# A change to a kernel

A Trainium2 kernel in Tile. Each change is traced through the code before it is run; then its result is given, and at the end why.

## The inputs

From the reference program:

~~~python
D_MODEL = 1024
BATCH = 1
SEQ = 512
DEPTH = 2
GRID_W = 64
CTX_LEN = 256
EPS = 1e-6
ATT_HEADS = 8
ATT_KV_HEADS = 2
ATT_HEAD_DIM = 64
ATT_WINDOW = 128
ATT_BLOCK = 128
ROPE_THETA = 10000.0
ML_HEADS = 4
ML_HEAD_DIM = 128
ML_CHUNK = 128
HY_WIDTH = 512
HY_ORDER = 2
HY_EMB_BANDS = 16
HY_EMB_DIM = 1 + 2 * HY_EMB_BANDS
HY_FILTER_WIDTH = 64
HY_SHORT = 3
HY_DECAY_TARGET = 1e-2
HY_DECAY_FAST = 0.3
HY_DECAY_SLOW = 1.5
D_FF = 2816
FFN_CONV = 3
ATT_Q = ATT_HEADS * ATT_HEAD_DIM
ATT_KV = ATT_KV_HEADS * ATT_HEAD_DIM
ML_W = ML_HEADS * ML_HEAD_DIM
ML_GATES = 2 * 2 * ML_HEADS
N_BRANCH = 3
BRANCH_W = 512
IN_SIZES = (ATT_Q, ATT_KV, ATT_KV, ML_W, ML_W, ML_W, ML_W, ML_GATES, 3 * HY_WIDTH, N_BRANCH * D_MODEL)
IN_WIDTH = sum(IN_SIZES)
IN_OFFSETS = tuple(int(o) for o in np.cumsum(IN_SIZES)[:-1])
kernel_name = 'hybrid_attn_mlstm_hyena_dit'
F32 = jnp.float32
_drawn_inputs = setup_inputs
def setup_inputs(seed: int = 0) -> dict:
    key = jax.random.key(seed)
    kit = iter(jax.random.split(key, 40))
    D = D_MODEL
    def nrm(shape, scale):
        return jax.random.normal(next(kit), shape, F32) * scale
    i_b = nrm((DEPTH, 2, ML_HEADS), 0.1)
    f_b = jnp.linspace(3.0, 6.0, ML_HEADS, dtype=F32) + nrm((DEPTH, 2, ML_HEADS), 0.1)
    return {
        'x': nrm((BATCH, SEQ, D), 1.0),
        'c': nrm((BATCH, D), 1.0),
        'ctx': nrm((BATCH, CTX_LEN, D), 1.0),
        'c_ctx': nrm((D,), 1.0),
        'ada_w': nrm((DEPTH, D, 6 * D), 0.5 * D ** -0.5),
        'ada_b': nrm((DEPTH, 6 * D), 0.02),
        'norm1_g': 1.0 + nrm((DEPTH, D), 0.05),
        'norm2_g': 1.0 + nrm((DEPTH, D), 0.05),
        'w_in': nrm((DEPTH, D, IN_WIDTH), D ** -0.5),
        'att_sink': nrm((DEPTH, ATT_HEADS), 0.5),
        'ml_gate_b': jnp.stack([i_b, f_b], axis=2),
        'ml_norm_g': 1.0 + nrm((DEPTH, ML_W), 0.05),
        'hy_short_w': nrm((DEPTH, HY_SHORT, 3 * HY_WIDTH), HY_SHORT ** -0.5),
        'hy_short_b': nrm((DEPTH, 3 * HY_WIDTH), 0.02),
        'hy_w1': nrm((DEPTH, HY_EMB_DIM, HY_FILTER_WIDTH), HY_EMB_DIM ** -0.5),
        'hy_b1': nrm((DEPTH, HY_FILTER_WIDTH), 0.02),
        'hy_w2': nrm((DEPTH, HY_FILTER_WIDTH, HY_FILTER_WIDTH), HY_FILTER_WIDTH ** -0.5),
        'hy_b2': nrm((DEPTH, HY_FILTER_WIDTH), 0.02),
        'hy_w3': nrm((DEPTH, HY_FILTER_WIDTH, HY_ORDER * 2 * HY_WIDTH), HY_FILTER_WIDTH ** -0.5),
        'hy_freq': 1.0 + nrm((DEPTH, 2, HY_FILTER_WIDTH), 0.1),
        'hy_skip': nrm((DEPTH, HY_ORDER, HY_WIDTH), 0.5),
        'w_branch': nrm((DEPTH, N_BRANCH, BRANCH_W, D), BRANCH_W ** -0.5),
        'w_out': nrm((DEPTH, D, D), D ** -0.5),
        'w_up': nrm((DEPTH, D, 2 * D_FF), D ** -0.5),
        'ffn_conv_w': nrm((DEPTH, FFN_CONV, 2 * D_FF), FFN_CONV ** -0.5),
        'ffn_conv_b': nrm((DEPTH, 2 * D_FF), 0.02),
        'w_down': nrm((DEPTH, D_FF, D), D_FF ** -0.5),
        'final_g': 1.0 + nrm((D,), 0.05),
    }
def setup_inputs(seed=0):
    import zlib
    import numpy as np
    out = dict(_drawn_inputs(seed))
    spreads = {}
    factors = {'norm1_g': 3.406,
     'norm2_g': 2.707,
     'att_sink': 64.0,
     'ml_norm_g': 8.0,
     'hy_short_b': 8.0,
     'hy_b1': 8.0,
     'hy_b2': 8.0,
     'hy_freq': 8.0,
     'ffn_conv_b': 7.388}
    for name, (base, spread) in spreads.items():
        noise = np.random.default_rng([zlib.crc32(name.encode()), seed]).standard_normal(out[name].shape)
        drawn = base * np.exp(spread * noise) if base else spread * noise
        out[name] = __import__('jax').numpy.asarray(drawn.astype(out[name].dtype))
    for name, factor in factors.items():
        out[name] = (out[name] * factor).astype(out[name].dtype)
    return out
~~~

## The kernel

This version passes the check below. Parts that the changes do not touch are left out, as marked.

~~~python
import math
from contextlib import ExitStack
import numpy as np
import concourse.bass as bass
import concourse.tile as tile
from concourse import mybir
from concourse._compat import with_exitstack
from concourse.masks import make_identity
F32 = mybir.dt.float32
F32R = mybir.dt.float32r
BF16 = mybir.dt.bfloat16
AF = mybir.ActivationFunctionType
ALU = mybir.AluOpType
AX = mybir.AxisListType
PSUM = bass.MemoryType.PSUM
DRAM = bass.MemoryType.DRAM
P = 128
D = 1024
KD = 8
SEQ = 512
CTX = 256
DEPTH = 2
NT = SEQ + CTX
DFF = 2816
NFF = 22
EPS = 1e-6
HYW = 512
M_ATT = 0
M_MG = 6
M_MK = 7
M_MV = 11
M_MQ = 15
M_MO = 19
M_HY = 23
M_GATE = 35
M_UP = 59
M_OUT = 103
N_M = 111
SV = {}
# ... lines 40 to 46 left out
NSV = _o
def _hi_lo(a):
    a = np.asarray(a, np.float64).astype(np.float32)
    m, e = np.frexp(a)
    h = np.ldexp(np.rint(m * 4096.0) / 4096.0, e).astype(np.float32)
    return np.stack([h, (a - h).astype(np.float32)])
def _ptile(a):
    n, w = a.shape
    return a.reshape(n // P, P, w).transpose(1, 0, 2)
def _dft(L):
    H = L // 2
# ... lines 58 to 69 left out
def _filter_consts(L, tau):
    f = np.float32
    t = np.arange(L, dtype=f)
    t_norm = t / f(max(L - 1, 1))
    w = (2.0 * math.pi * t.astype(np.float64) / L).astype(f)
    bands = np.linspace(1e-4, 15, 16).astype(f)
    wb = (w[:, None] * bands).astype(f)
    z = np.concatenate([t_norm[:, None], np.cos(wb).astype(f), -np.sin(wb).astype(f)], axis=-1)
    zt = np.ascontiguousarray(z.T[:, tau])
    deltas = np.abs(np.linspace(math.log(1e-2) / 1.5, math.log(1e-2) / 0.3, HYW)).astype(f)
    dec = np.exp((-t_norm[:, None] * deltas).astype(f)).astype(f)[tau]
    return zt, np.ascontiguousarray(dec.reshape(L // P, P, HYW))
def _rope_consts():
    rows = SEQ // 64
    row = np.repeat(np.arange(rows, dtype=np.float32), 64)
    col = np.tile(np.arange(64, dtype=np.float32), rows)
    inv = (10000.0 ** (-np.arange(16, dtype=np.float64) / 16)).astype(np.float32)
    ang = np.concatenate([row[:, None] * inv, col[:, None] * inv], axis=-1).astype(np.float32)
    cs = np.tile(np.cos(ang).T, (4, 1)).astype(np.float32)
    sn = np.tile(np.sin(ang).T, (4, 1)).astype(np.float32)
    sn[0:32] *= -1.0
    sn[64:96] *= -1.0
    return cs, sn
# ... lines 93 to 105 left out
def _att_order():
    o = []
    for g in range(4):
        o += list(range(g * 64, g * 64 + 64)) + list(range((4 + g) * 64, (4 + g) * 64 + 64))
    return np.array(o)
def _mtiles(w):
    k, n = w.shape
    return w.reshape(k // P, P, n // P, P).transpose(2, 1, 0, 3).reshape(n // P, P, (k // P) * P)
# ... lines 114 to 152 left out
        def chan(v):
            return v.reshape(-1, P).T
        def chan3(v, n):
            return v.reshape(3, n, P).transpose(2, 1, 0).reshape(P, 3 * n)
# ... lines 157 to 161 left out
        def v64(v, w=pad64):
            return np.concatenate([v, w])[:, None]
# ... lines 164 to 180 left out
    def __init__(self, lat, ctx):
        self.lat, self.ctx = lat, ctx
    def __getitem__(self, key):
        p, c = key
        return self.lat[p, c] if c.start < SEQ else self.ctx[p, c.start - SEQ:c.stop - SEQ]
class Lane:
    def __init__(self, rate, gens):
        self.rate, self.gens, self.credit, self.steps = rate, list(gens), 0.0, 0
    def step(self):
        while self.gens:
            try:
                c = next(self.gens[0])
                self.steps += 1
                return c
            except StopIteration:
                self.gens.pop(0)
        return None
class Prog:
    NG1 = (18, 13)
    NG2 = (18, 16)
    RATE = ({'filt': 1.72, 'ada': 1.362, 'mlg': 0.55, 'att': 1.16, 'ml': 1.258, 'hy': 1.09}, {'filt': 0.389, 'ada': 0.512, 'mlg': 0.7, 'att': 0.84, 'ml': 1.75, 'hy': 1.15})
    SIZES = {'A0': (18, 23), 'A1': (8, 38), 'mix': (20, 19), 'E': (16, 28), 'ffn0': (20, 21), 'ffn1': (28, 0)}
    BOUNDS = ((0, 2, 4, 6, 8, 10, 12, 14, 16, 18, 22), (0, 4, 8, 12, 16, 20, 22))
    FILL = (6.0, 6.0, 6.0)
    SQP = ((), (0, 1, 2, 3, 4, 5, 6, 7))
    AHEAD = 50
    EARLY = True
    KEEP = (4, 2)
    MID = (3, 1)
    TAKE = 50
    FADDS = 7
    WB = (4, 3)
    FINP = (1, 4)
    NTAIL = 3
    ADDS = 6
    ZDVE = True
    VERBOSE = False
    def __init__(self, tc, es, aps, dbg=None):
        self.tc, self.nc, self.a, self.dbg = tc, tc.nc, aps, dbg or {}
        nc = self.nc
        self.n = 0
        self.lanes, self.deferred, self.late = [], [], []
        pool = lambda name, bufs, **k: es.enter_context(tc.tile_pool(name=name, bufs=bufs, **k))
        self.cp = pool("const", 1)
        self.wp = pool("weights", 2)
        self.hp = pool("hl", 16)
        self.dp = pool("dram", 1, space=DRAM)
        self.pg = pool("psg", 3, space=PSUM)
        c = self.cp
        a = aps
        self.cv = c.tile([P, 16], F32, name="cv")
        nc.sync.dma_start(self.cv, a["cv"])
        self.ident = c.tile([P, P], F32, name="ident")
        make_identity(nc, self.ident)
        self.identb = c.tile([P, P], BF16, name="identb")
        nc.vector.tensor_copy(self.identb, self.ident)
        self.nident = c.tile([P, 64], F32R, name="nident")
        for h in (0, 64):
            nc.vector.tensor_scalar(self.nident[h:h + 64, :], self.ident[h:h + 64, h:h + 64], -1.0, None, op0=ALU.mult)
        self.ones = c.tile([P, P], F32, name="ones")
        nc.vector.memset(self.ones, 1.0)
        self.eps = c.tile([P, 1], F32, name="eps")
        nc.vector.memset(self.eps, EPS)
        self.sv = [c.tile([P, NSV], F32, name=f"sv{l}") for l in range(DEPTH)]
        self.fg = c.tile([P, KD], F32, name="fg")
        self.maskb = c.tile([P, 2, P], BF16, name="maskb")
        self.mod = [c.tile([P, 48, 2], F32, name=f"mod{l}") for l in range(DEPTH)]
        self.A = {(l, i): c.tile([P, KD, 2], F32, name=f"A{l}{i}") for l in range(DEPTH) for i in (1, 2)}
        self.sil = c.tile([P, KD, 32], F32, name="sil")
        self.silb = c.tile([P, 2, D], F32, name="silb")
        self.g_dram, self.feat = {}, {}
    def load_consts(self):
        nc, a = self.nc, self.a
        nc.gpsimd.dma_start(self.sv[1], a["sv"][1])
        nc.gpsimd.dma_start(self.fg, a["fg"])
        nc.gpsimd.dma_start(self.maskb, a["masks"])
    def svs(self, l, name, i=0, w=1):
        o = SV[name][0] + i
        return self.sv[l][:, o:o + w]
    def uid(self, s):
        self.n += 1
        return f"{s}_{self.n}"
    def T(self, s="t", shape=None, dt=F32):
        return self.mp.tile(shape or [P, NT], dt, tag="T", name=self.uid(s), bufs=self.nT)
    def H(self, s="h", shape=None, dt=F32):
        if not self.nH:
            return self.T(s, shape or [P, 512], dt)
        return self.mp.tile(shape or [P, 512], dt, tag="H", name=self.uid(s), bufs=self.nH)
    def HL(self, s="hl"):
        return self.hp.tile([P, NT], F32R, tag="HL", name=self.uid(s), bufs=16)
    def M(self, s="pm"):
        return self.pm.tile([P, 512], F32, tag="m", name=self.uid(s), bufs=self.nM)
    def G(self, s="pg"):
        return self.pg.tile([P, 512], F32, tag="g", name=self.uid(s), bufs=3)
    def psum(self, n):
        self.nM = n
        return self.tc.tile_pool(name=self.uid("psm"), bufs=n, space=PSUM)
    def dump(self, name, ap, idx=None):
        if name in self.dbg:
            d = self.dbg[name]
            self.nc.sync.dma_start(d if idx is None else d[idx], ap)
    def split(self, h, l, src, pool=False):
        nc = self.nc
        nc.scalar.copy(h, src)
        (nc.gpsimd if pool else nc.vector).tensor_tensor(l, src, h.bitcast(F32), op=ALU.subtract)
    def spawn(self, rate, *gens, stays=False):
        lane = Lane(rate, gens)
        lane.stays = stays
        lane.t0 = self.clock
        lane.name = gens[0].__name__
        lane.cost = 0.0
        self.lanes.append(lane)
        return lane
    clock = 0.0
    def tick(self, us):
        self.clock += us
        for lane in self.lanes:
            lane.credit += us * lane.rate
            while lane.credit > 0 and lane.gens:
                c = lane.step()
                if c is None:
                    break
# ... lines 303 to 309 left out
    def fill(self, n):
        for _ in range(n):
            next(self.spare, None)
    def finish(self, what=""):
        left = 0.0
        while any(what == "all" or not x.stays for x in self.lanes):
            for lane in self.lanes:
                if what == "all" or not lane.stays:
                    c = lane.step()
                    left += c or 0.0
            self.lanes = [x for x in self.lanes if x.gens]
        if self.VERBOSE:
            print(what, "left over", round(left, 1), "at", round(self.clock))
    def raw(self, src, n=1024):
        raw = self.wp.tile([P, 1024], F32, tag="wr", name=self.uid("wr"), bufs=self.WB[0])
        self.nc.sync.dma_start(raw[:, :n], src)
        return raw
    def weight(self, src, n=1024, raw=None, ahead=None):
        raw = self.raw(src, n) if raw is None else raw
        wh = self.wp.tile([P, 1024], F32R, tag="wh", name=self.uid("wh"), bufs=self.WB[1])
        wl = self.wp.tile([P, 1024], F32R, tag="wl", name=self.uid("wl"), bufs=self.WB[1])
        with self.tc.high_priority(self.AHEAD if ahead is None else ahead):
            self.split(wh[:, :n], wl[:, :n], raw[:, :n])
        return wh, wl
    def kstep(self, ps, w, ks, xh, xl, lo, hi, first, last):
        wh, wl = w
        for i, (a, b) in enumerate(((wh, xh), (wh, xl), (wl, xh))):
            self.nc.tensor.matmul(ps[:, :hi - lo], a[:, ks], b[:, lo:hi], start=(first and i == 0), stop=(last and i == 2))
    def gemm_part(self, w, off, xh, xl, lo, hi, other=False):
        ps = self.M() if other else self.G()
        nk = len(xh)
        for k in range(nk):
            self.kstep(ps, w, slice(off + k * P, off + k * P + P), xh[k], xl[k], lo, hi, k == 0, k == nk - 1)
            self.tick(3 * max(0.109, (hi - lo) * 0.422e-3))
        return lo, hi, ps
    def gemm(self, w, off, xh, xl, parts):
        for lo, hi, _ in parts:
            yield self.gemm_part(w, off, xh, xl, lo, hi)
    def proj(self, l, m, parts):
        w = self.weight(self.a["wA"][l, m])
        return list(self.gemm(w, 0, self.hlh, self.hll, parts))
    def proj_first(self, l, ms, parts, mid=None):
        ws = [self.weight(self.a["wA"][l, m]) for m in ms]
# ... lines 353 to 356 left out
        for i, (lo, hi, _) in enumerate(parts):
            if i and mid is None:
                self.run_deferred()
            pss = [ps[:, lo:hi] for ps in one] if joint else [self.G() if i == 0 else self.M() for _ in ms]
            for group in ((0,), (1,), (2,)) if i else ((0, 1, 2),):
                for k in range(KD):
                    for j in group:
                        self.kstep(pss[j], ws[j], slice(k * P, k * P + P), self.hlh[k], self.hll[k], lo, hi, k == 0, k == KD - 1)
                    self.tick(3 * len(group) * max(0.109, (hi - lo) * 0.422e-3))
                    if i == 0 and k == mid:
                        self.run_deferred()
            for o, ps in zip(outs, pss):
# ... lines 369 to 371 left out
    def run_deferred(self):
        for f in self.deferred:
            f()
        for rate, *gens in self.late:
            self.spawn(rate, *gens)
        self.deferred, self.late = [], []
    def parts(self, l, ctx=None):
        ctx = l < DEPTH - 1 if ctx is None else ctx
        return [(0, SEQ, 0), (SEQ, NT, 1)] if ctx else [(0, SEQ, 0)]
    def fine_parts(self, l):
        return self.parts(l) if l < DEPTH - 1 else [(0, 256, 0), (256, SEQ, 0)]
    def ada_prepare(self):
        nc = self.nc
        t = self.cp.tile([P, 16], F32, name="silt")
        nc.scalar.activation(t, self.cv, AF.Tanh, scale=0.5)
        nc.vector.scalar_tensor_tensor(t, t, 1.0, self.cv, op0=ALU.add, op1=ALU.mult)
        nc.vector.memset(self.sil, 0.0)
        for j in range(2):
            nc.vector.tensor_scalar(self.sil[:, :, j], t[:, j * 8:j * 8 + 8], 0.5, None, op0=ALU.mult)
    def ada_load(self, b, tiles):
        parts, k = [], 0
        for t in tiles:
            n = t.shape[1] // 512
            o = (k % 2) * 512
            self.nc.sync.dma_start(t, self.a["adaw"][b, k // 2, :, o:o + n * 512])
            parts += [t[:, i * 512:i * 512 + 512] for i in range(n)]
            k += n
        return parts
    def ada_products(self, aw):
        ps = self.M("adap")
        for k in range(KD):
            g = k % 4
            self.nc.tensor.matmul(ps[32 * g:32 * g + 32, :], self.sil[:, k, :], aw[k], start=(k < 4), stop=(k >= 4))
        return ps
    def ada_take(self, l, b, ps):
        nc = self.nc
        ev = self.H("adae")
        nc.scalar.copy(ev, ps)
        p2 = self.M("adaq")
        for c in range(4):
            nc.tensor.transpose(p2[:, c * P:(c + 1) * P], ev[:, c * P:(c + 1) * P], self.ident)
        m = self.mod[l][:, b * 4:b * 4 + 4, :]
        nc.vector.tensor_reduce(m, p2.rearrange("p (c g r) -> p c r g", g=4, r=32)[:, :, 0:2, :], axis=AX.X, op=ALU.add)
        self.ada_end(l, b, 2)
    def ada_end(self, l, b, n):
        nc = self.nc
        m = self.mod[l][:, b * 4:b * 4 + 4, 0:n]
        nc.vector.tensor_tensor(m, m, self.svs(l, "adab", b * 4, 4).unsqueeze(2).to_broadcast([P, 4, n]), op=ALU.add)
        for i in (1, 2):
            for h in range(2):
                if b == (2 if i == 1 else 8) + h:
                    g = self.svs(l, f"n{i}g", 4 * h, 4).unsqueeze(2).to_broadcast([P, 4, n])
                    nc.vector.scalar_tensor_tensor(self.A[l, i][:, 4 * h:4 * h + 4, 0:n], m, 1.0, g, op0=ALU.add, op1=ALU.mult)
    def ada_rows(self, l, blocks):
        nc = self.nc
        for b in blocks:
            n = 2 if l < DEPTH - 1 or b < 4 else 1
            for c in range(4):
                aw = self.raw(self.a["adat"][l * 48 + b * 4 + c - 16])
                for v in range(n):
                    prod = aw
                    if v < n - 1:
                        prod = self.wp.tile([P, 1024], F32R, tag="wl", name=self.uid("wl"), bufs=self.WB[1])
# ... lines 435 to 440 left out
    def silu_rows(self):
        nc = self.nc
        nc.gpsimd.dma_start(self.silb.rearrange("p v k -> p (v k)"), self.a["cb"].rearrange("v k -> (v k)").partition_broadcast(P))
        for v in range(2):
            s = self.silb[:, v, :]
            t = self.wp.tile([P, 1024], F32, tag="wr", name=self.uid("wr"), bufs=self.WB[0])
            nc.scalar.activation(t, s, AF.Tanh, scale=0.5)
            nc.vector.scalar_tensor_tensor(s, t, 1.0, s, op0=ALU.add, op1=ALU.mult)
            nc.vector.tensor_scalar(s, s, 0.5, None, op0=ALU.mult)
    def square_sums(self, x, lo, hi, pool=(), adds=KD - 2):
        nc = self.nc
        n = hi - lo
        ps = self.M("ss")
        acc = None
        for k in range(KD):
            sq = self.H("sq")
            if k in pool:
                nc.gpsimd.tensor_tensor(sq[:, :n], x[k][:, lo:hi], x[k][:, lo:hi], op=ALU.mult)
            else:
                nc.scalar.activation(sq[:, :n], x[k][:, lo:hi], AF.Square)
            if acc is None:
                acc = sq
            elif k <= adds:
                nc.vector.tensor_tensor(acc[:, :n], acc[:, :n], sq[:, :n], op=ALU.add)
            if k >= adds:
                nc.tensor.matmul(ps[:, :n], self.ones, (acc if k == adds else sq)[:, :n], start=(k == adds),
                                 stop=(k == KD - 1))
        return ps, n
    def rstd_of(self, sums, table=True):
        rs = []
        if table:
            self.tc.keep_in_program_order(self.nc.scalar.preload_act_table_set("natural_log_exp_and_others"))
        for ps, n in sums:
            r = self.H("rstd")
            self.nc.scalar.activation(r[:, :n], ps[:, :n], AF.Ln, bias=self.eps, scale=1.0 / D)
            rs.append(r)
        for r, (ps, n) in zip(rs, sums):
            self.nc.scalar.activation(r[:, :n], r[:, :n], AF.Exp, scale=-0.5)
        return rs
    def rstd(self, x, lo, hi, adds=KD - 2):
        return self.rstd_of([self.square_sums(x, lo, hi, adds=adds)])[0]
    def norm_alloc(self):
        self.hlh, self.hll = [self.HL("hh") for _ in range(KD)], [self.HL("hlo") for _ in range(KD)]
    def norm_part(self, l, i, x, part, r=None, ks=range(KD)):
        nc = self.nc
        lo, hi, j = part
        n = hi - lo
        r = self.rstd(x, lo, hi) if r is None else r
        A = self.A[l, i]
        sh = self.mod[l][:, (0 if i == 1 else 24):(8 if i == 1 else 32), :]
        last = None
        for k in list(ks) + [None]:
            if k is not None:
                t = self.H("nx")[:, :n]
                a, b = A[:, k, j:j + 1], sh[:, k, j:j + 1]
                h, lw = self.hlh[k][:, lo:hi], self.hll[k][:, lo:hi]
                nc.vector.scalar_tensor_tensor(t, x[k][:, lo:hi], a, r[:, :n], op0=ALU.mult, op1=ALU.mult)
                nc.scalar.activation(h, t, AF.Identity, bias=b)
                now = (lw, t, b, h.bitcast(F32))
            if last:
                nc.vector.scalar_tensor_tensor(*last, op0=ALU.add, op1=ALU.subtract)
            last = now
    def sin_of(self, out, ps, b, freq, m, n):
        nc = self.nc
        a = self.H("sa")
# ... lines 506 to 521 left out
    def features(self, l, lengths):
        gens = [self.feature(l, L) for L in lengths]
        while gens:
            for g in list(gens):
                c = next(g, None)
                if c is None:
                    gens.remove(g)
                else:
                    yield c
# ... lines 531 to 548 left out
        nc.scalar.copy(hd[0:64, :L], h[0:64, :L])
        nc.vector.tensor_tensor(hd[64:128, :L], h[64:128, :L], hh[64:128, :L].bitcast(F32), op=ALU.subtract)
        yield 1.5
        self.feat[l, L] = hd
    def filters(self, l, L, resident, overlap):
        nc, a = self.nc, self.a
        s = "5" if L == SEQ else "2"
        nT = L // P
        while (l, L) not in self.feat:
            yield 1.0
        hd = self.feat[l, L]
        dec, gc = {}, {}
        if resident:
            for t in range(nT):
                dec[t] = self.H("dec")
                nc.sync.dma_start(dec[t], a["dec" + s][t])
        prev = None
        for it in [(o, hf) for o in range(2) for hf in range(2)] + [None]:
            sd = []
            steps = [self.filter_taps(l, L, hd, dec, it, sd)] if it else []
            if prev:
                steps.append(self.filter_dft(l, L, gc if resident else None, *prev))
            if not overlap:
                steps.reverse()
            while steps:
                for g in list(steps) if overlap else steps[:1]:
                    c = next(g, None)
                    if c is None:
                        steps.remove(g)
                    else:
                        yield c
            prev = (it, sd)
    def filter_taps(self, l, L, hd, dec, it, out):
        nc, a = self.nc, self.a
        s = "5" if L == SEQ else "2"
        nT = L // P
        o, hf = it
        w3 = self.H("w3")
        b = (o * 2 + hf) * 512
        nc.sync.dma_start(w3, a["hw3"][l, :, b:b + 512])
        ds = []
        for t in range(nT):
            if t in dec:
                ds.append(dec[t][:, hf * 256:hf * 256 + 256])
            elif t % 2 == 0:
                d = self.H("dec")
                nc.sync.dma_start(d.rearrange("p (t c) -> p t c", t=2),
                                  a["dec" + s][t:t + 2, :, hf * 256:hf * 256 + 256].rearrange("t p c -> p t c"))
                ds += [d[:, 0:256], d[:, 256:512]]
        w3h, w3l = self.H("w3h", dt=F32R), self.H("w3l", dt=F32R)
# ... lines 599 to 602 left out
        for t in range(nT + 1):
# ... lines 604 to 615 left out
            if t < nT:
                ps = self.M()
                nc.tensor.matmul(ps, hd[:, t * P:(t + 1) * P], w3h, start=True, stop=False)
                nc.tensor.matmul(ps, hd[:, t * P:(t + 1) * P], w3l, start=False, stop=True)
            yield 1.3
        skip = self.H("skip", [1, 256])
# ... lines 622 to 647 left out
    def filter_dft(self, l, L, gc, it, sd):
        nc = self.nc
        s = "5" if L == SEQ else "2"
        H = L // 2
        nT, nK = L // P, H // P
        hT = nT // 2
        o, hf = it
        ev = []
        gc = {} if gc is None else gc
        def dft(c, half):
            if (c, half) not in gc:
                gc[c, half] = []
                for hl in range(2):
                    tl = self.H("gc", dt=F32R)
                    nc.gpsimd.dma_start(tl[:, :hT * H].rearrange("p (t k) -> p t k", k=H),
                                        self.a["g" + s][c, hl, half * hT:half * hT + hT].rearrange("t p k -> p t k"))
                    gc[c, half].append(tl)
            return gc[c, half]
        for half in range(2):
            pps = [self.M("pp") for _ in range(nK)]
            for c in range(2):
                g = dft(c, half)
                cs = slice(c * 256, c * 256 + 256)
                for kt in range(nK):
                    n = 0
                    for t in range(hT):
                        ks = slice(t * H + kt * P, t * H + kt * P + P)
                        for u, v in ((0, 0), (0, 1), (1, 0)):
                            nc.tensor.matmul(pps[kt][:, cs], g[u][:, ks], sd[half * hT + t][v][:, cs], start=(n == 0),
                                             stop=(n == 3 * hT - 1))
                            n += 1
                yield 0.7 * nK
            if half == 0:
                for p in pps:
                    e = self.H("pe")
                    nc.scalar.copy(e, p)
                    ev.append(e)
        for kt in range(nK):
            pe, po = ev[kt], pps[kt]
            glo, ghi = self.H("glo"), self.H("ghi")
            nc.vector.tensor_tensor(glo, pe, po, op=ALU.add)
            nc.vector.tensor_tensor(ghi[:, 0:256], pe[:, 0:256], po[:, 0:256], op=ALU.subtract)
            nc.vector.tensor_tensor(ghi[:, 256:512], po[:, 256:512], pe[:, 256:512], op=ALU.subtract)
            for tl, kk in ((glo, kt), (ghi, nK + kt)):
                d = self.dp.tile([P, 512], F32, name=self.uid("gd"))
                nc.sync.dma_start(d, tl)
                self.g_dram[l, L, o, hf, kk] = d
            yield 1.0
    def evac(self, dst, outs):
        for lo, hi, ps in outs:
            self.nc.scalar.copy(dst[:, lo:hi], ps[:, :hi - lo])
    def conv(self, l, dst, outs, w, b):
        nc = self.nc
        V, mul, add = nc.vector.scalar_tensor_tensor, ALU.mult, ALU.add
        for lo, hi, ps in outs:
            n = hi - lo
            nc.scalar.activation(dst[:, lo:hi], ps[:, :n], AF.Identity, bias=b, scale=w(1))
            V(dst[:, lo + 1:hi], ps[:, 0:n - 1], w(0), dst[:, lo + 1:hi], op0=mul, op1=add)
            V(dst[:, lo:hi - 1], ps[:, 1:n], w(2), dst[:, lo:hi - 1], op0=mul, op1=add)
        for (lo, hi, ps), (lo2, hi2, ps2) in zip(outs, outs[1:]):
            if hi == lo2 and hi != SEQ:
                V(dst[:, hi:hi + 1], ps[:, hi - lo - 1:hi - lo], w(0), dst[:, hi:hi + 1], op0=mul, op1=add)
                V(dst[:, hi - 1:hi], ps2[:, 0:1], w(2), dst[:, hi - 1:hi], op0=mul, op1=add)
    def att_proj(self, l):
# ... lines 712 to 724 left out
        for g in range(4):
# ... lines 726 to 731 left out
            else:
                self.rope_add(*pend)
                self.att["q"].append(self.stacked(pend[0], parts[-1][1], False))
            pend = (q, rq)
        self.att_last = pend
    def att_finish(self, l):
        self.rope_add(*self.att_last)
        self.att["q"].append(self.stacked(self.att_last[0], self.parts(l)[-1][1], False))
        self.rope = None
    def rope_swap(self, q):
        r = self.H("rt")
        for b in range(0, P, 64):
            self.nc.sync.dma_start(r[b:b + 32, :], q[b + 32:b + 64, :SEQ])
            self.nc.sync.dma_start(r[b + 32:b + 64, :], q[b:b + 32, :SEQ])
        return r
    def rope_add(self, q, r):
        nc = self.nc
        nc.gpsimd.tensor_tensor(r, r, self.rope[1], op=ALU.mult)
        nc.vector.tensor_tensor(q[:, :SEQ], q[:, :SEQ], self.rope[0], op=ALU.mult)
        nc.vector.tensor_tensor(q[:, :SEQ], q[:, :SEQ], r, op=ALU.add)
# ... lines 752 to 766 left out
    def chunk(self, c):
        return slice(c * P, c * P + P)
    def tok_major(self, src, dst):
        nc = self.nc
        for i in (0, 4):
            w = min(4, 6 - i)
            pt = self.M()
            for j in range(w):
                nc.tensor.transpose(pt[:, j * P:(j + 1) * P], src[:, self.chunk(i + j)], self.ident)
            if isinstance(dst, list):
                for j in range(w):
                    nc.scalar.copy(dst[i + j], pt[:, j * P:(j + 1) * P])
            else:
                nc.scalar.copy(dst[:, i:i + w, :], pt[:, :w * P].rearrange("p (c t) -> p c t", t=P))
    def hy_proj(self, l):
        nc = self.nc
        for m in range(12):
            outs = self.proj(l, M_HY + m, self.parts(l))
            u = self.T("u")
            self.conv(l, u, outs, lambda j: self.svs(l, "hysw", m * 3 + j), self.svs(l, "hysb", m))
            n = outs[-1][1]
            nc.sync.dma_start(self.hyd[:, m, :n], u[:, :n])
    def fold(self, kind, half, base, L):
        nc = self.nc
        H = L // 2
        fs = []
        for i in range(2):
            u, f = self.H("u"), self.H("fold")
            nc.sync.dma_start(u[:, :L], self.hyd[:, kind * 4 + half * 2 + i, base:base + L])
            up, dn = u[:, H:L], u[:, 0:H][:, ::-1]
            nc.vector.tensor_tensor(f[:, 0:H], up, dn, op=ALU.add)
            nc.vector.tensor_tensor(f[:, H:L], up, dn, op=ALU.subtract)
            fs.append(f)
        return fs
    def fold_tok(self, fs, H, jt):
        pt = self.M()
        for i in range(2):
            for s in range(2):
                o = s * 256 + i * P
                self.nc.tensor.transpose(pt[:, o:o + P], fs[i][:, s * H + jt * P:s * H + jt * P + P], self.ident)
        return pt
    def pair_products(self, ps, g, sub, parts):
        nc = self.nc
        t1, t2 = self.H("t1"), self.H("t2")
        h, lo = parts
        v = lambda t: t.rearrange("p (s c) -> p s c", s=2)
        re, im = slice(0, 256), slice(256, 512)
        nc.vector.tensor_tensor(t1, ps, g, op=ALU.mult)
        nc.vector.tensor_tensor(t1[:, re], t1[:, re], t1[:, im], op=ALU.subtract if sub else ALU.add)
        nc.vector.tensor_tensor(v(t2), v(ps), v(g)[:, ::-1, :], op=ALU.mult)
        self.split(h[:, re], lo[:, re], t1[:, re])
        (nc.vector if self.ZDVE else nc.gpsimd).tensor_tensor(t2[:, im], t2[:, re], t2[:, im], op=ALU.add)
        self.split(h[:, im], lo[:, im], t2[:, im])
    def hy_consts(self, L):
        nc = self.nc
        H = L // 2
        nJ = H // P
        d = {}
        src = self.a["d5" if L == SEQ else "d2"]
        per = 512 // (nJ * H)
        for i0 in range(0, 12, per):
            t = self.H("dc", dt=F32R)
            nc.gpsimd.dma_start(t.rearrange("p (i c) -> p i c", i=per), src[i0:i0 + per].rearrange("i p c -> p i c"))
            for i in range(per):
                for j in range(nJ):
                    o = i * nJ * H + j * H
                    d[(i0 + i) // 2, (i0 + i) % 2, j] = t[:, o:o + H]
        return d
    def hy_mix(self, l, out):
# ... lines 836 to 842 left out
        while lanes:
            for g in list(lanes):
                c = next(g, None)
                if c is None:
# ... lines 847 to 869 left out
    def hy_body(self, l, L, half, st, out, nxt_start):
        nc = self.nc
        base = 0 if L == SEQ else SEQ
        H = L // 2
# ... lines 874 to 879 left out
        for o in range(2):
# ... lines 881 to 888 left out
            for kt in range(nK + 1):
                if kt < nK:
# ... lines 891 to 895 left out
                    for c in range(2):
# ... lines 897 to 899 left out
                        for i, (u, v) in enumerate(seq):
                            nc.tensor.matmul(pu[:, cs], u, v, start=(i == 0), stop=(i == len(seq) - 1))
                    yield 1.0
                    zh, zl = self.H("zh", dt=F32R), self.H("zl", dt=F32R)
# ... lines 904 to 907 left out
                if pend is not None:
                    k0, zh0, zl0 = pend
                    mir, kk = k0 // nJ, k0 % nJ
                    for c in range(2):
                        kind = (0 if not mir else 4) + c
                        dh, dl = d[kind, 0, kk], d[kind, 1, kk]
                        if o == 0:
                            cs = slice(c * 256, c * 256 + 256)
                            for j in range(nJ):
                                js = slice(j * P, j * P + P)
                                for i, (u, v) in enumerate(W3((dh[:, js], dl[:, js]), (zh0[:, cs], zl0[:, cs]))):
                                    nc.tensor.matmul(acc[j][:, cs], u, v, start=(k0 == 0 and c == 0 and i == 0),
                                                     stop=(k0 == nK - 1 and c == 1 and i == 2))
                        else:
# ... lines 922 to 961 left out
    def att_mix(self, l, out):
# ... lines 963 to 965 left out
        nsink = self.cp.tile([P, 8], F32, tag="nsink", name=self.uid("nsink"), bufs=1)
# ... lines 967 to 969 left out
        def blocks_of(qb):
            return ([b for b in (qb - 1, qb, qb + 1) if 0 <= b < 4] if qb < 4 else []) + [4, 5]
        def scores(it):
# ... lines 973 to 975 left out
            ps = self.ps3.tile([P, 1536], F32, tag="s3", name=self.uid("s3"), bufs=1)
            kh, kl = k[0][kv], k[1][kv]
            def dots(o, j, ks, n, stop):
                qh = q[2 * p + j][kv]
                nc.tensor.matmul(ps[:, o:o + n], qh[:, self.chunk(qb)], kh[:, ks], start=True, stop=False)
                nc.tensor.matmul(ps[:, o:o + n], qh[:, self.chunk(qb)], kl[:, ks], start=False, stop=stop)
# ... lines 982 to 993 left out
        def softmax(it):
# ... lines 995 to 998 left out
            sm = self.cp.tile([P, 8], F32, tag="attsm", name=self.uid("sm"), bufs=4)
# ... lines 1000 to 1010 left out
        def normalize(it):
            qb, p, kv = it
            s = st[it]
            sm, w = s["sm"], (s["nloc"] + 2) * P
            nc.vector.tensor_tensor(sm[:, 6:8], sm[:, 2:4], self.svs(l, "sink", kv * 4 + 2 * p, 2), op=ALU.add)
            nc.scalar.activation(sm[:, 6:8], sm[:, 6:8], AF.Exp)
            nc.vector.tensor_tensor(sm[:, 4:6], sm[:, 4:6], sm[:, 6:8], op=ALU.add)
            nc.vector.reciprocal(sm[:, 4:6], sm[:, 4:6])
            for j in range(2):
                nc.vector.tensor_scalar(s["p"][j][:, :w], s["p"][j][:, :w], sm[:, 4 + j:5 + j], None, op0=ALU.mult)
        def transposes(it, i0):
            s = st[it]
            nloc, blocks = s["nloc"], s["blocks"]
            n = min(2, len(blocks) - i0)
            if n <= 0:
                return
            tp = self.M("tp")
            for i in range(n):
                for j in range(2):
                    c = i0 + i if j == 0 else (i0 + i + 2 if i0 + i < nloc else i0 + i - nloc)
                    nc.tensor.transpose(tp[:, i * 256 + j * P:i * 256 + j * P + P], s["p"][j][:, c * P:c * P + P], self.ident)
            s["tp"] = (tp, n, i0)
        def take(it):
            s = st[it]
            if "tp" not in s:
                return
            tp, n, i0 = s.pop("tp")
            ev = self.H("pT")
            if i0 == 2:
                nc.scalar.copy(ev[:, :n * 256], tp[:, :n * 256])
            else:
                nc.vector.tensor_copy(ev[:, :n * 256], tp[:, :n * 256])
            for i in range(n):
                s["pT", i0 + i] = ev[:, i * 256:(i + 1) * 256]
        def values(it):
            qb, p, kv = it
            if kv == 0:
                return
            s2 = (st.pop((qb, p, 0)), st.pop(it))
            blocks = s2[0]["blocks"]
            po = self.M("po")
            for i, b in enumerate(blocks):
                for g in range(2):
                    ds_ = slice(g * 64, g * 64 + 64)
                    nc.tensor.matmul(po[ds_, 0:256], v[:, b, ds_], s2[g]["pT", i], start=(i == 0), stop=(i == len(blocks) - 1))
            st["po"] = (po, qb, p)
        def put():
            if "po" in st:
                po, qb, p = st.pop("po")
                o = self.H("o")
                nc.scalar.copy(o[:, 0:256], po[:, 0:256])
                nc.sync.dma_start(out[:, 2 * p:2 * p + 2, self.chunk(qb)], o[:, 0:256].rearrange("p (g t) -> p g t", t=P))
        n = len(items)
        at = lambda i: items[i] if 0 <= i < n else None
# ... lines 1065 to 1133 left out
    def mq_proj(self, l, h):
        t = self.T("mq")
        self.evac(t, self.proj(l, M_MQ + h, self.parts(l)))
        self.ml["q"].append(t)
    def rev_copy(self, f, dst, src):
        f(dst[0:32, :], src[0:32, :])
        f(dst[32:64, 0:512], src[32:64, 0:512][:, ::-1])
        f(dst[32:64, 512:768], src[32:64, 512:768][:, ::-1])
# ... lines 1142 to 1146 left out
        for lo, hi, ps in outs:
# ... lines 1148 to 1155 left out
    def ml_gates(self, l):
# ... lines 1157 to 1166 left out
        def scan(u, v, op):
            for i in range(7):
                s = 1 << i
                nc.vector.tensor_tensor(v3(v)[:, :, s:P], v3(u)[:, :, s:P], v3(u)[:, :, 0:P - s], op=op)
                nc.gpsimd.tensor_copy(v3(v)[:, :, 0:s], v3(u)[:, :, 0:s])
                u, v = v, u
                yield 0.9
            self.scanned = u, v
# ... lines 1175 to 1184 left out
        st = self.cp.tile([64, 24], F32, tag="mlst", name=self.uid("mlst"), bufs=1)
        MP, ML, DC, DN = st[:, 0:6], st[:, 6:12], st[:, 12:18], st[:, 18:24]
# ... lines 1187 to 1218 left out
        self.mld = self.dp.tile([P, 4, NT], F32, name=self.uid("mld"))
        nc.sync.dma_start(self.mld[0:64, 2, :], mh.bitcast(F32))
        nc.sync.dma_start(self.mld[0:64, 3, :], ml.bitcast(F32))
        self.dcb = dcb = self.cp.tile([P, 2, 4, 6], F32, tag="dcb", name=self.uid("dcb"), bufs=1)
# ... lines 1223 to 1240 left out
    def ml_load(self):
        nc = self.nc
        for x, name in ((0, "q1"), (1, "q2")):
            t = self.T("qt", [P, 6, P])
            nc.sync.dma_start(t.rearrange("p c t -> p (c t)"), self.mld[:, x, :])
            self.ml[name] = t
        self.ml["mn"] = self.T("mn", [P, NT], F32R)
        for x in range(2):
            nc.gpsimd.dma_start(self.ml["mn"][64 * x:64 * x + 64, :], self.mld[0:64, 2 + x, :])
    def small(self, s):
        return self.mp.tile([P, 130], F32, tag="small", name=self.uid(s), bufs=8)
    def ml_mix(self, l, out):
# ... lines 1253 to 1255 left out
        KS = float(P) ** -0.5
        outs = list(range(6)) if need else list(range(4))
        nch = len(outs)
        q1, q2, mn, dcb = ml["q1"], ml["q2"], ml["mn"], self.dcb
        prepared, tails = {}, []
        def prep(h):
            while len(ml["q"]) <= h:
                yield 1.0
            k, q = ml["k"][h], ml["q"][h]
            st = self.T("st", [P, 6, P])
            for i in range(0, nch, 4):
# ... lines 1267 to 1270 left out
                yield 1.0
                nc.scalar.mul(st[:, i:i + len(cs), :], pt[:, :len(cs) * P].rearrange("p (c t) -> p c t", t=P), KS)
            prepared[h, "st"] = st
            for d in range(2):
                r = d * 32 + h
                dt = self.T("dt", [P, 6, P])
                for i in range(0, nch, 4):
                    w = min(4, nch - i)
                    pt = self.M()
                    nc.tensor.matmul(pt[:, :w * P], self.nident[:, r:r + 1].to_broadcast([P, P]),
                                     mn[:, i * P:(i + w) * P], start=True, stop=False)
                    nc.tensor.matmul(pt[:, :w * P], self.identb,
                                     self.maskb[:, d, :].unsqueeze(1).to_broadcast([P, w, P]), start=False, stop=True)
                    yield 0.9
                    for j in range(w):
# ... lines 1286 to 1289 left out
        def chain(h):
# ... lines 1291 to 1293 left out
            C = [None, None]
# ... lines 1295 to 1314 left out
            for i in range(6):
                for d in range(2):
# ... lines 1317 to 1328 left out
                    if i < 5:
                        nc.tensor.matmul(pu[:, 260:389], gk[:, :P], vv, start=True, stop=True)
                    finish_now = list(pend)
                    pend.append((d, c, i, pu))
                    if finish_now:
# ... lines 1334 to 1339 left out
        def tail(h, nm):
            hs = self.T("hs", [P, 6, P])
            for d in range(2):
                r = d * 32 + h
                rc = self.cp.tile([P, 6, 2], F32, tag="rc", name=self.uid("rc"), bufs=2)
# ... lines 1345 to 1356 left out
            ms = self.cp.tile([P, 6], F32, tag="ms", name=self.uid("ms"), bufs=2)
# ... lines 1358 to 1366 left out
            for i in range(0, nch, 4):
# ... lines 1368 to 1372 left out
                b = self.chunk(cs[0]).start
                w = len(cs) * P
                nc.scalar.copy(y[:, b:b + w], pt[:, :w])
                nc.sync.dma_start(out[:, h, b:b + w], y[:, b:b + w])
# ... lines 1377 to 1389 left out
    def gate_proj(self, l, dst, ms, first=None):
        nc = self.nc
        row = lambda m: M_MO + m if m < 4 else M_GATE + m - 4
        for i, m in enumerate(ms):
            outs = first[i] if first and i < len(first) else self.proj(l, row(m), self.parts(l))
            t = self.T("gt")
            for lo, hi, ps in outs:
                nc.scalar.activation(t[:, lo:hi], ps[:, :hi - lo], AF.Tanh, scale=0.5)
            n = outs[-1][1]
            nc.sync.dma_start(dst[:, m, :n], t[:, :n])
# ... lines 1400 to 1421 left out
    def merge(self, l, r, branches, gates, y, b, nxt=None):
# ... lines 1423 to 1425 left out
        for m in range(KD):
# ... lines 1427 to 1434 left out
            for lo, hi, ps in self.gemm(w, (m % 2) * 512, bh, bl, self.parts(l)):
# ... lines 1436 to 1441 left out
                if r == 2:
                    nc.scalar.mul(h2[:, lo:hi], s, 0.5)
                    nc.vector.scalar_tensor_tensor(l2[:, lo:hi], s, 0.5, h2[:, lo:hi].bitcast(F32), op0=ALU.mult,
                                                   op1=ALU.subtract)
            if nxt and m == 3:
                nxt()
    def residual(self, l, p, m, x, ahead=0):
        def take(lo, hi, j, ps):
            with self.tc.high_priority(ahead):
                self.nc.vector.scalar_tensor_tensor(x[m][:, lo:hi], ps[:, :hi - lo], self.mod[l][:, p * 8 + m, j:j + 1],
                                                    x[m][:, lo:hi], op0=ALU.mult, op1=ALU.add)
        return take
    def out_proj(self, l, x, part_done):
        fine = self.fine_parts(l)
        ntail = self.NTAIL
        for m in range(KD - ntail):
            w = self.weight(self.a["wA"][l, M_OUT + m])
            for lo, hi, j in self.parts(l):
                self.residual(l, 2, m, x)(lo, hi, j, self.gemm_part(w, 0, self.hlh, self.hll, lo, hi)[2])
        ws = [self.weight(self.a["wA"][l, M_OUT + m]) for m in range(KD - ntail, KD)]
        xh, xl = self.hlh, self.hll
        for lo, hi, j in fine:
            for i, w in enumerate(ws):
                self.residual(l, 2, KD - ntail + i, x, self.TAKE if lo else 0)(lo, hi, j, self.gemm_part(w, 0, xh, xl, lo, hi, lo > 0)[2])
            part_done((lo, hi, j))
    def ffn(self, l, x, part_done):
        nc = self.nc
        parts, fine = self.parts(l), self.fine_parts(l)
        n = parts[-1][1]
        bounds = self.BOUNDS[l]
        f = {}
        def down(c, last, ms=range(KD)):
            k0, k1 = bounds[c], bounds[c + 1]
            nk = k1 - k0
            per = 8 // nk
            fh, fl = [f[i][0] for i in range(k0, k1)], [f[i][1] for i in range(k0, k1)]
            def load(m0):
                raw = self.wp.tile([P, 1024], F32, tag="wr", name=self.uid("wr"), bufs=self.WB[0])
                nc.sync.dma_start(raw.rearrange("p (m c) -> p m c", m=per),
                                  self.a["wD"][l, m0:m0 + per, :, k0 * P:k1 * P].rearrange("m p c -> p m c"))
                wh = self.wp.tile([P, 1024], F32R, tag="wh", name=self.uid("wh"), bufs=self.WB[1])
                wl = self.wp.tile([P, 1024], F32R, tag="wl", name=self.uid("wl"), bufs=self.WB[1])
                self.split(wh, wl, raw)
                return wh, wl
            if last:
                ws = [load(m0) for m0 in range(0, KD, per)] if per >= 4 else None
                for lo, hi, j in fine:
                    for m in range(KD):
                        if m % per == 0:
                            w = ws[m // per] if ws else load(m)
                        self.residual(l, 5, m, x, self.TAKE if lo else 0)(
                            lo, hi, j, self.gemm_part(w, (m % per) * nk * P, fh, fl, lo, hi, lo > 0 and m % 2 == 1)[2])
                    part_done((lo, hi, j))
                return
            for m in ms:
                if m % per == 0:
                    w = load(m)
                for lo, hi, j in parts:
                    self.residual(l, 5, m, x)(lo, hi, j, self.gemm_part(w, (m % per) * nk * P, fh, fl, lo, hi)[2])
        todo = None
        first = self.proj_first(l, (M_UP, M_UP + 1, M_UP + 2), fine, mid=self.MID[l])
        for c in range(len(bounds) - 1):
            for i in range(bounds[c], bounds[c + 1]):
                gv = []
                for s in range(2):
                    m = 2 * i + s
                    outs = first[m] if m < 3 else self.proj(l, M_UP + m, parts)
                    u = self.T("u")
                    self.conv(l, u, outs, lambda j: self.svs(l, "ffw", m * 3 + j), self.svs(l, "ffb", m))
                    gv.append(u)
                ug, uv = (t[:, :n] for t in gv)
                t = self.T("t")
                t = t[:, :n]
                nc.scalar.activation(t, ug, AF.Tanh, scale=0.5)
                nc.vector.scalar_tensor_tensor(ug, t, 1.0, ug, op0=ALU.add, op1=ALU.mult)
                nc.vector.scalar_tensor_tensor(ug, ug, 0.5, uv, op0=ALU.mult, op1=ALU.mult)
                h, lo = self.T("fh", dt=F32R), self.T("fl", dt=F32R)
                self.split(h[:, :n], lo[:, :n], ug)
                f[i] = (h, lo)
                cut = KD - (self.KEEP[l] if c == len(bounds) - 2 else 0)
                if i == bounds[c] and todo is not None:
                    down(todo, False, range(cut))
                if i == bounds[c + 1] - 1 and cut < KD:
                    down(todo, False, range(cut, KD))
            todo = c
        down(todo, True)
    def start(self, xd, feats):
# ... lines 1529 to 1533 left out
        wt = lambda tag, n: [self.wp.tile([P, 1024], F32, tag=tag, name=self.uid(tag), bufs=self.WB[tag != "wr"]) for _ in range(n)]
        aw = {}
        aw[0] = self.ada_load(0, wt("wr", 4))
        aw[2] = self.ada_load(2, [self.hp.tile([P, NT], F32, tag="HL", name=self.uid("aw"), bufs=16)[:, :512] for _ in range(KD)])
# ... lines 1538 to 1540 left out
        aw[3] = self.ada_load(3, [self.H("aw") for _ in range(KD)])
        sums = [self.square_sums(x, lo, hi, self.SQP[j]) for lo, hi, j in self.parts(0)]
        rs = self.rstd_of(sums)
        next(feats[0])
        p0 = self.ada_products(aw[0])
# ... lines 1546 to 1559 left out
        def products(pss, part, k):
            lo, hi, _ = part
            for ps, w in zip(pss, ws):
                self.kstep(ps, w, slice(k * P, k * P + P), self.hlh[k], self.hll[k], lo, hi, k == 0, k == KD - 1)
            self.tick(9 * (hi - lo) * 0.422e-3)
# ... lines 1565 to 1589 left out
    def main(self, out):
        nc, tc, a = self.nc, self.tc, self.a
        dr = lambda name, k, n: self.dp.tile([P, k, n], F32, name=self.uid(name))
        xd = a["xT"]
        for l in range(DEPTH):
            R = self.RATE[l]
# ... lines 1596 to 1601 left out
            with tc.tile_pool(name=f"mixa{l}", bufs=1) as self.mp, self.psum(5) as self.pm:
# ... lines 1603 to 1631 left out
            with tc.tile_pool(name=f"mix{l}", bufs=1) as self.mp:
# ... lines 1633 to 1635 left out
                with tc.tile_pool(name=f"ps3{l}", bufs=1, space=PSUM) as self.ps3, self.psum(2) as self.pm:
# ... lines 1637 to 1645 left out
            with tc.tile_pool(name=f"mixe{l}", bufs=1) as self.mp, self.psum(5) as self.pm:
# ... lines 1647 to 1650 left out
                self.gh = self.cp.tile([P, 4], F32, tag="gh", name=self.uid("gh"), bufs=1)
# ... lines 1652 to 1661 left out
            with tc.tile_pool(name=f"ffn{l}", bufs=1) as self.mp, self.psum(5) as self.pm:
# ... lines 1663 to 1667 left out
                def second(part):
                    if part[0] == 0:
                        self.norm_alloc()
                        self.norm_part(l, 2, x, part)
                    else:
                        self.deferred.append(lambda: self.norm_part(l, 2, x, part, self.rstd(x, *part[:2], adds=self.ADDS)))
                self.out_proj(l, x, second)
                if need:
                    self.spawn(1 / 28, self.ada_rows(1, range(0, 4)))
                    self.late.append((self.RATE[1]["filt"], self.features(1, (SEQ,)), self.filters(1, SEQ, False, False)))
                for k in range(KD):
                    self.dump(f"xa{l}", x[k][:, :n], (slice(None), k))
                if need:
                    xs = dr("xs", KD, NT)
                    def done(part):
                        lo, hi, _ = part
                        if lo == 0:
                            self.norm_alloc()
                            self.norm_part(l + 1, 1, x, part)
                        for k in range(KD):
                            nc.sync.dma_start(xs[:, k, lo:hi], x[k][:, lo:hi])
# ... lines 1689 to 1691 left out
                else:
                    sums = []
                    def done(part):
                        lo, hi, _ = part
                        sums.append((part, self.square_sums(x, lo, hi, adds=self.FADDS if lo == 0 else 0)))
                        if not self.EARLY and hi < SEQ:
                            return
                        rs = self.rstd_of([s for _, s in sums], lo == 0)
                        for ((lo, hi, _), s), r in zip(sums, rs):
                            for k0 in range(0, KD, 2):
# ... lines 1702 to 1715 left out
def hybrid_backbone_kernel(ctx: ExitStack, tc: tile.TileContext, aps, out, dbg=None):
    Prog(tc, ctx, aps, dbg).main(out)
def kernel(**inputs):
# ... lines 1719 to 1721 left out
    arrays.update(_constants())
    nc = bacc.Bacc("TRN2", target_bir_lowering=False, num_devices=1)
    aps, arr = {}, {}
    for k, v in arrays.items():
        arr[f"in_{k}"] = v
        aps[k] = nc.dram_tensor(f"in_{k}", v.shape, mybir.dt.from_np(v.dtype), kind="ExternalInput").ap()
    out = nc.dram_tensor("out_0", (P, KD, SEQ), F32, kind="ExternalOutput").ap()
# ... lines 1729 to 1734 left out
~~~

## The check

Each version is built for the chip and then run in the instruction-level simulator with its race detector on. The run must end, and the outputs must be finite and agree with the reference within bounds. A version can fail by a data race, a semaphore race, a deadlock, NaN or inf, wrong values, a read of memory that it has not written, or a refusal by the build. The simulator fills memory that was never written with NaN and refuses most reads of bytes that still belong to an earlier tile. Tile gives a tile its slot at its first write; tiles of one tag take their slots in the order in which the code first writes them, while other ready work may be reordered; a deadlock over slots is found when the kernel is built. The race detector takes semaphore waits and drains, with what follows from them, as order. Queue order serves between TensorE's matmuls and transposes, except in the row-tile case below; on another engine it does not order a compute instruction's write after an earlier compute instruction's read, whatever the distance. It also counts as data races, when nothing orders them, two engines on one PSUM bank and 32-partition quadrant, reads included; two matmuls from different row tiles of one tiling mode into one bank and quadrant; and two Pool instructions in which different Q7 cores both read or both write the same 16 partitions, the cores being counted from each operand's start partition. A wait on an engine's compute instruction covers its earlier compute instructions. Most reads of SBUF or PSUM bytes last written under another tensor's name are refused, padding included.

## Change 1, to the kernel above

~~~diff
--- before.py
+++ after.py
@@ -215,6 +215,7 @@
     ADDS = 6
     ZDVE = True
     VERBOSE = False
+    HOLD = (1, 4, 5)
     def __init__(self, tc, es, aps, dbg=None):
         self.tc, self.nc, self.a, self.dbg = tc, tc.nc, aps, dbg or {}
         nc = self.nc
@@ -570,8 +571,11 @@
                 steps.append(self.filter_dft(l, L, gc if resident else None, *prev))
             if not overlap:
                 steps.reverse()
+            step = 0
             while steps:
-                for g in list(steps) if overlap else steps[:1]:
+                step += 1
+                now = steps[:1] if overlap and len(steps) > 1 and step in self.HOLD else list(steps) if overlap else steps[:1]
+                for g in now:
                     c = next(g, None)
                     if c is None:
                         steps.remove(g)
~~~

### Trace

1. The diff, in order.
 - `HOLD = (1, 4, 5)` is a class tuple. `self.HOLD` is read only in `filters`.
 - `step = 0` and `step += 1` count rounds of the `while steps` loop, restarting for each item of the `for it in` loop.
 - `now` replaces the iterated list. No instruction, operand, shape, DMA or semaphore is added. What moves is the tracing order of `filter_taps` against `filter_dft`: tags "H" and "m", tiles `sd`, `gc`, `pps`, `ev` and `g_dram`.

2. Does the conditional parse as intended? It reads A if hold, else (`list(steps)` if overlap, else `steps[:1]`). With `overlap` False the result is `steps[:1]`, as before. Therefore `self.filters(1, SEQ, False, False)` is unchanged. The overlap callers sit in lines left out.

3. Which generator is held? `steps` gets taps first and dft second, and `reverse` runs only without overlap. On rounds 1, 4 and 5 only taps runs, and dft of `prev` waits. Item 0 has `prev` None, so one generator runs and the length test disables the hold. The final item None has dft alone, with the same result. Items 1, 2 and 3 are affected.

4. Can the loop stick or lose a generator? `now` is a fresh slice or list, so `steps.remove(g)` is safe. If taps ends on a held round, it is removed, and the next round has length 1 and runs dft. `step` always grows, so the hold ends after 5. Every generator still runs to its end.

5. Rounds for L=512 (nT=4, nK=2, hT=2), from the printed dft yields.
 - Before: dft resumes in rounds 1 (half 0, c 0), 2 (half 0, c 1), 3 (two copies, half 1, c 0), 4 (half 1, c 1), 5 and 6 (kt 0 and 1).
 - After: rounds 2, 3, 6, 7, 8 and 9.
 - Taps resumes each round; its five loop yields fill rounds 1 to 5. Its tail in lines 622 to 647 is left out.
 Dft trails by one round at first, then by three.

6. Is data read before it exists? Dft reads `prev`'s `sd`. `prev = (it, sd)` is set after the inner loop drains, so that list is complete. Taps writes a fresh list `sd = []`. Taps uses the `dec` tiles and `hd`, dft the `gc` tiles. `gc[c, half]` is filled inside dft before its matmuls. No value crosses between the two in the same item.

7. Are the `g_dram` tiles ready for the consumer? Each has a unique `self.dp.tile` and its own write. `finish` drains lanes that do not stay; its printed loop steps until `gens` is empty. A later write shifts only tracing time, because the last item ends `filters` with all dfts exhausted.

8. PSUM tag "m", `self.psum(5)`: two `pps` tiles for half 0 are written in round 2 and copied only in round 6, so they span taps rounds 4 and 5. Does that starve taps? Each taps round with t < 4 takes one `self.M()`. Its evacuation is in lines left out, apparently the following round. Two held plus one or two taps tiles makes at most four of five. `proj_first` may hold three more across ticks, but its matmuls and evacuations do not need the taps tiles. The earlier version already had `pps` open across a yield. No fixed cycle follows.

9. Bank sharing: every M tile is [P, 512] F32, 2 KiB, one bank. Two live tiles never share a bank, and matmuls into one `pps` stay in one generator. The `start` flags of c=0 and c=1 follow each other in the same bank with disjoint columns. Clearing bits after the c=0 group ends loses nothing, since that group is complete. The hold does not place another group inside either.

10. SBUF tag "H": does the extra lag exceed `nH`? Previous `sd` is eight tiles (`sd[t][v]`). Half 0's four have their last read traced in round 3 rather than 2. Half 1's four move from round 4 to round 7. New taps tiles traced in rounds 5 to 7 therefore overlap up to four more old tiles. A cycle needs a taps tile waiting for a slot of old `sd` while the freeing matmuls need a later-traced `gc` or `pe` tile. If `gc` is resident, item 1's dft still loads it first, and items 2 and 3 need none. The value of `nH`, the resident flag and the tail of taps are left out, so the total cannot be formed.

11. Semaphores and same-engine hazards are generated by Tile from tile accesses, and no manual order is touched. Arithmetic inside each generator keeps its order, so values are unchanged.

12. Weighing: data flow closes through `prev = (it, sd)` being set after the drain. The riskiest access is the longer life of half 1's `sd` tiles in tag "H". The one fault still possible is a slot deadlock at build, which no printed line establishes. The forecast is a pass, with deadlock as the alternative.

Verdict before the run: it passes the check (chance of passing: 66 in 100).

### Result

The version deadlocked.

~~~text
DeadlockException: Deadlock detected!
Tile mlst_2880_16021 (needed by I-16022, InstMemset from kernel.py::1191) is waiting for a slot of tag 'mlst' of pool 'const' (bufs=1); all of that tag's slots are held by mlst_304_1384.
Tile nsink_2999_16690 (needed by I-16691, InstTensorScalarPtr from kernel.py::971) is waiting for a slot of tag 'nsink' of pool 'const' (bufs=1); all of that tag's slots are held by nsink_668_3253.
Tile gh_3750_20456 (needed by I-20457, InstTensorScalarPtr from kernel.py::1656) is waiting for a slot of tag 'gh' of pool 'const' (bufs=1); all of that tag's slots are held by gh_1567_8190.
Tile gc_230_1016 (needed by I-1017, InstDMACopy from kernel.py::666) is waiting for a slot of tag 'H' of pool 'mixa0' (bufs=23); all of that tag's slots are held by dec_151_664, dec_152_666, dec_153_668, dec_154_670, gc_202_879, gc_203_881, gc_212_924, gc_213_926, gc_226_986, gc_227_988, hd_150_657, hsin_121_470, ht_209_912, ht_214_943, ht_217_959, ht_220_970, pe_222_980, pe_223_982, sdh_190_822, sdh_193_836, sdl_191_823, sdl_194_837, skip_228_1005.
Tile wh_482_2225 (needed by I-2227, InstTensorCopy from kernel.py::285) is waiting for a slot of tag 'wh' of pool 'weights' (bufs=3); all of that tag's slots are held by wh_391_1814, wh_424_1985, wh_447_2090.
Tile wr_572_2657 (needed by I-2658, InstDMACopy from kernel.py::326) is waiting for a slot of tag 'wr' of pool 'weights' (bufs=4); all of that tag's slots are held by wr_481_2223, wr_505_2335, wr_531_2449, wr_559_2572.
Tile pg_406_1921 (needed by I-1922, InstMatmult from kernel.py::338) is waiting for a slot of tag 'g' of pool 'psg' (bufs=3); all of that tag's slots are held by pg_360_1662, pg_379_1756, pg_393_1818.
If the tiles on a line above must be live at the same time, raise bufs= for their tag or give some of them another tag.
  line 1733, in kernel: with tile.TileContext(nc) as tc:
~~~

## Why change 1 failed

Another version passed the same check. Against the failing version:

~~~diff
--- before.py
+++ after.py
@@ -215,7 +215,6 @@
     ADDS = 6
     ZDVE = True
     VERBOSE = False
-    HOLD = (1, 4, 5)
     def __init__(self, tc, es, aps, dbg=None):
         self.tc, self.nc, self.a, self.dbg = tc, tc.nc, aps, dbg or {}
         nc = self.nc
@@ -479,7 +478,10 @@
             self.nc.scalar.activation(r[:, :n], r[:, :n], AF.Exp, scale=-0.5)
         return rs
     def rstd(self, x, lo, hi, adds=KD - 2):
-        return self.rstd_of([self.square_sums(x, lo, hi, adds=adds)])[0]
+        self.table()
+        return self.rstd_of([self.square_sums(x, lo, hi, adds=adds)], False)[0]
+    def table(self):
+        self.tc.keep_in_program_order(self.nc.scalar.preload_act_table_set("natural_log_exp_and_others"))
     def norm_alloc(self):
         self.hlh, self.hll = [self.HL("hh") for _ in range(KD)], [self.HL("hlo") for _ in range(KD)]
     def norm_part(self, l, i, x, part, r=None, ks=range(KD)):
@@ -571,11 +573,8 @@
                 steps.append(self.filter_dft(l, L, gc if resident else None, *prev))
             if not overlap:
                 steps.reverse()
-            step = 0
             while steps:
-                step += 1
-                now = steps[:1] if overlap and len(steps) > 1 and step in self.HOLD else list(steps) if overlap else steps[:1]
-                for g in now:
+                for g in list(steps) if overlap else steps[:1]:
                     c = next(g, None)
                     if c is None:
                         steps.remove(g)
@@ -1494,7 +1493,7 @@
                         if m % per == 0:
                             w = ws[m // per] if ws else load(m)
                         self.residual(l, 5, m, x, self.TAKE if lo else 0)(
-                            lo, hi, j, self.gemm_part(w, (m % per) * nk * P, fh, fl, lo, hi, lo > 0 and m % 2 == 1)[2])
+                            lo, hi, j, self.gemm_part(w, (m % per) * nk * P, fh, fl, lo, hi, lo > 0 and m > 2)[2])
                     part_done((lo, hi, j))
                 return
             for m in ms:
~~~

The H line shows 23 of 23 slots held: four `dec`, six `gc`, `hd_150`, `hsin_121`, four `ht`, two `pe`, four `sdh`/`sdl`, and `skip_228`. `gc_230` waits. The names fit the item-0 dft traced beside the item-1 taps. The three `gc` pairs are (0,0), (1,0) and (0,1) by `(c, half)`, so `gc_230` starts (1,1).

The holds on steps 1, 4 and 5 move dft's fourth resume, which loads (1,1), from round 4 to round 7. By then the taps have passed their five loop yields. The message's numbering puts all four `ht` and then `skip_228` ahead of `gc_230`.

Nothing can then be freed. The four `sd` tiles and two `pe` wait for the half-1 products, which need `gc_230`. The resident `gc`, `dec` and `hd` serve later items. Not all the lines that use `hsin_121` are printed; the message only shows that it is held. The `ht` tiles and `skip_228` likely wait for the taps' tail, whose new H tiles come after `gc_230` in the tag's order. The other tags' lines are likely consequences.

The deciding rule comes from the checker's description: tiles of one tag are first written in code order. Deleting `HOLD` and restoring `for g in list(steps) if overlap else steps[:1]` cures this by tracing (1,1) before the last `ht` tiles and `skip`.

On a chip. The build stops while the instructions are being ordered, so no program exists and nothing reaches a chip.

The trace in hindsight. Step 10 went wrong. It asked about the right tag, then stopped at "the total cannot be formed", listing `nH` as left out. `SIZES` prints `'A0': (18, 23)`, and 23 is the count the message gives.

It followed old `sd` tiles only. Its claim that a cycle "needs a taps tile waiting for a slot of old `sd`" was false: in the message the dft's own `gc_230` waits, while the taps' `ht` tiles and `skip_228` are among the holders. It passed over the first dft's loads with "item 1's dft still loads it first", without asking what the taps had taken before (1,1). Its own round table in step 5 put that load in round 7, while `skip = self.H("skip", [1, 256])` follows a loop of five yields. For a resident filter, four `dec`, eight `gc`, `hd`, four `sd`, two `pe`, four `ht` and `skip` make 24, already above 23 without `hsin_121`.

Step 5's "five loop yields fill rounds 1 to 5" is likely one round early: the name order puts `skip_228` next to `gc_230`, in round 7. Step 12 did name a slot deadlock as the remaining danger but ranked it below a pass. The PSUM tag "m" of step 8 is not in the message.

To carry over. When a change delays one of two interleaved generators that share a tag, list in trace order the tiles each has taken before the delayed one's next allocation, and compare the live count with the tag's slots, resident tiles included.
